# A change to a kernel

A Trainium2 kernel in Tile. Each change is traced through the code before it is run; then its result is given, and at the end why.

## The inputs

From the reference program:

~~~python
D_MODEL = 2048
BATCH = 1
SEQ = 256
DEPTH = 1
CHUNK = 64
Q_BLOCK = 128
HEAD_DIM = 128
N_SB_HEADS = 8
N_DIFF_HEADS = 4
SB_WIDTH = N_SB_HEADS * HEAD_DIM
DIFF_WIDTH = N_DIFF_HEADS * 2 * HEAD_DIM
D_MIX = SB_WIDTH + DIFF_WIDTH
IN_COLS = 3 * SB_WIDTH + 3 * DIFF_WIDTH
ROPE_THETA = 10000.0
N_GROUPS = 4
EXPERTS_PER_GROUP = 8
N_EXPERTS = N_GROUPS * EXPERTS_PER_GROUP
D_EXPERT = 512
TOP_K_INNER = 2
NORM_EPS = 1e-6
NEG_INF = -1e30
kernel_name = "hybrid_stickbreak_diffattn_hmoe"
_drawn_inputs = setup_inputs
def setup_inputs(seed: int = 0) -> dict:
    key = jax.random.key(seed)
    ks = jax.random.split(key, 20)
    f32 = jnp.float32
    nrm = lambda k, shape, sc: (jax.random.normal(k, shape, f32) * sc)
    return {
        "x": nrm(ks[0], (BATCH, SEQ, D_MODEL), 1.0),
        "attn_norm_gain": 1.0 + nrm(ks[1], (DEPTH, D_MODEL), 0.02),
        "w_in": nrm(ks[2], (DEPTH, D_MODEL, IN_COLS), D_MODEL ** -0.5),
        "sb_norm_gain": 1.0 + nrm(ks[3], (DEPTH, HEAD_DIM), 0.02),
        "diff_lambda_q1": nrm(ks[4], (DEPTH, HEAD_DIM), 0.1),
        "diff_lambda_k1": nrm(ks[5], (DEPTH, HEAD_DIM), 0.1),
        "diff_lambda_q2": nrm(ks[6], (DEPTH, HEAD_DIM), 0.1),
        "diff_lambda_k2": nrm(ks[7], (DEPTH, HEAD_DIM), 0.1),
        "diff_subln_gain": 1.0 + nrm(ks[8], (DEPTH, 2 * HEAD_DIM), 0.02),
        "w_out": nrm(ks[9], (DEPTH, D_MIX, D_MODEL), D_MIX ** -0.5),
        "ffn_norm_gain": 1.0 + nrm(ks[10], (DEPTH, D_MODEL), 0.02),
        "w_group_router": nrm(ks[11], (DEPTH, D_MODEL, N_GROUPS), D_MODEL ** -0.5),
        "b_group_router": nrm(ks[12], (DEPTH, N_GROUPS), 0.01),
        "w_expert_router": nrm(ks[13], (DEPTH, D_MODEL, N_EXPERTS), D_MODEL ** -0.5),
        "b_expert_router": nrm(ks[14], (DEPTH, N_EXPERTS), 0.01),
        "w_gate": nrm(ks[15], (DEPTH, N_EXPERTS, D_MODEL, D_EXPERT), D_MODEL ** -0.5),
        "w_up": nrm(ks[16], (DEPTH, N_EXPERTS, D_MODEL, D_EXPERT), D_MODEL ** -0.5),
        "w_down": nrm(ks[17], (DEPTH, N_EXPERTS, D_EXPERT, D_MODEL), D_EXPERT ** -0.5),
        "final_norm_gain": 1.0 + nrm(ks[18], (D_MODEL,), 0.02),
    }
def setup_inputs(seed=0):
    import zlib
    import numpy as np
    out = dict(_drawn_inputs(seed))
    spreads = {}
    factors = {'diff_lambda_q1': 3.294,
     'diff_subln_gain': 10.604,
     'b_group_router': 14.504,
     'b_expert_router': 22.578,
     'final_norm_gain': 8.046,
     'sb_norm_gain': 6.074,
     'ffn_norm_gain': 4.51}
    for name, (base, spread) in spreads.items():
        noise = np.random.default_rng([zlib.crc32(name.encode()), seed]).standard_normal(out[name].shape)
        drawn = base * np.exp(spread * noise) if base else spread * noise
        out[name] = __import__('jax').numpy.asarray(drawn.astype(out[name].dtype))
    for name, factor in factors.items():
        out[name] = (out[name] * factor).astype(out[name].dtype)
    return out
~~~

## The kernel

This version passes the check below. Parts that the changes do not touch are left out, as marked.

~~~python
import math
from collections import deque
from contextlib import ExitStack
import numpy as np
import concourse.bacc as bacc
import concourse.bass as bass
import concourse.tile as tile
from concourse import mybir
from concourse._compat import with_exitstack
from concourse.bass import ds
from concourse.bass_utils import run_bass_kernel_spmd
F32 = mybir.dt.float32
F32R = mybir.dt.float32r
BF = mybir.dt.bfloat16
I32 = mybir.dt.int32
AF = mybir.ActivationFunctionType
OP = mybir.AluOpType
AX = mybir.AxisListType
PSUM = bass.MemoryType.PSUM
P = 128
T = 256
D = 2048
KC = D // P
NB = 4
HD = 128
NSB, NDF = 8, 4
NG, EG, NE = 4, 8, 32
F = 512
C = 64
NWARM, NKEEP = 16, 9
NA, NBR, NCR = 8, 5, 6
EPS = 1e-6
NEG = -1e30
LAM_INIT = 0.8 - 0.6 * math.exp(-0.3 * 0)
CHUNK = 64
def _layout(*cols):
    at, lo = {}, 0
    for n, w in cols:
        at[n] = (lo, lo + w)
        lo += w
    return at, lo
_C1, _W1 = _layout(("ident", P), ("iota", P), ("eiota", NE))
_C2, _W2 = _layout(("mstrict", P), ("mchunk", P))
_C3, _W3 = _layout(("cos", T), ("sin", T))
_C4, _W4 = _layout(("tri", P), ("wt4", 2 * NG))
def _constants():
    cs = [np.zeros((P, w), np.float32) for w in (_W1, _W2, _W3, _W4)]
    def put(name, a):
        for c, at in zip(cs, (_C1, _C2, _C3, _C4)):
            if name in at:
                c[:, at[name][0]:at[name][1]] = np.asarray(a, np.float32)
    i = np.arange(P)
    put("ident", np.eye(P))
    put("iota", np.broadcast_to(np.arange(1, P + 1), (P, P)))
    put("tri", i[:, None] < i[None, :])
    put("eiota", np.broadcast_to(np.arange(NE), (P, NE)))
    put("wt4", np.broadcast_to(np.tile(np.arange(NG, 0, -1), 2), (P, 2 * NG)))
    put("mstrict", np.where(i[None, :] < i[:, None], 0.0, NEG))
    put("mchunk", np.where(i[None, :] // CHUNK <= i[:, None] // CHUNK, 0.0, NEG))
    half = HD // 2
    inv = (np.float32(1.0) / np.power(np.float32(10000.0),
                                      np.arange(half, dtype=np.float32) / np.float32(half))).astype(np.float32)
    ang = np.arange(T, dtype=np.float32)[:, None] * inv[None, :]
    put("cos", np.tile(np.cos(ang).T, (2, 1)))
    put("sin", np.tile(np.sin(ang).T, (2, 1)))
    return cs
@with_exitstack
def block_kernel(ctx: ExitStack, tc: tile.TileContext, a: dict, out: bass.AP):
    nc = tc.nc
    sync, act, dve, pe, pool = nc.sync, nc.scalar, nc.vector, nc.tensor, nc.gpsimd
    scale = 1.0 / math.sqrt(HD)
    con = ctx.enter_context(tc.tile_pool(name="con", bufs=1))
    ring_a = ctx.enter_context(tc.tile_pool(name="ring_a", bufs=NA))
    def slot(pl):
        return pl.tile([P, 2048], F32, tag="slot", name="slot")
    s_attn = ExitStack()
    s_p1 = ExitStack()
    xt = s_p1.enter_context(tc.tile_pool(name="xt", bufs=1))
    wsp = s_p1.enter_context(tc.tile_pool(name="wsp", bufs=3))
    acc_ps = s_p1.enter_context(tc.tile_pool(name="acc_ps", bufs=4, space=PSUM))
    at = s_attn.enter_context(tc.tile_pool(name="at", bufs=2))
    at_ps = s_attn.enter_context(tc.tile_pool(name="at_ps", bufs=4, space=PSUM))
    smallp = con.tile([P, 2 * KC + 3], F32, name="smallp")
    act.dma_start(smallp, a["gains"])
    ga, gsb, gdf = smallp[:, :KC], smallp[:, KC:KC + 1], smallp[:, KC + 1:KC + 3]
    gfp = smallp[:, KC + 3:]
    c1 = con.tile([P, _W1], F32, name="c1")
    c2 = at.tile([P, _W2], F32, name="c2", bufs=1)
    x2 = con.tile([P, 2, D], F32, name="x2")
    rbias = con.tile([P, NG + NE], F32, name="rbias")
    def K(name):
        lo, hi = _C1[name] if name in _C1 else _C2[name]
        return (c1 if name in _C1 else c2)[:, lo:hi]
    ident = K("ident")
    xTf = [slot(ring_a).rearrange("p (k t) -> p k t", k=8) for _ in range(2)]
    def quarters(name):
        h, l = [], []
        for i in range(4):
            h.append(xt.tile([P, 4, T], F32R, tag="h%d" % i, name=name + "h"))
            l.append(xt.tile([P, 4, T], F32R, tag="l%d" % i, name=name + "l"))
        return h, l
    xh, xl = quarters("x")
    def load_x(k0, k1):
        xs = xTf[k0 // 8][:, k0 % 8:k0 % 8 + k1 - k0]
        sync.dma_start(xs, a["xT"][:, k0:k1])
        for i in range(k1 - k0):
            c = k0 + i
            h, l = xh[c // 4][:, c % 4], xl[c // 4][:, c % 4]
            act.activation(h, xs[:, i], AF.Copy, scale=ga[:, c:c + 1])
            dve.scalar_tensor_tensor(l, xs[:, i], ga[:, c:c + 1], h.bitcast(F32),
                                     op0=OP.mult, op1=OP.subtract)
    half_c = con.tile([P, 8], F32, name="half_c")
    pool.memset(half_c, -0.5)
    act.activation(con.tile([P, 8], F32, name="tbl"), half_c, AF.Copy)
    def rstd_of(dst, ss, n):
        dve.tensor_scalar(dst, ss, 1.0 / n, EPS, op0=OP.mult, op1=OP.add)
        pool.tensor_tensor(dst, dst, half_c[:, :dst.shape[1]], op=OP.pow)
    def ps4():
        return at_ps.tile([P, 512], F32, tag="ps", name="ps")
    rs1 = con.tile([P, 2], F32, name="rs1")
    rsb = at.tile([P, T], F32, name="rsb", bufs=1)
    cosr = at.tile([P, T], F32, name="cosr", bufs=1)
    sinr = at.tile([P, 2, T], F32, name="sinr", bufs=1)
    nlam = con.tile([P, 1], F32, name="nlam")
    ss1 = con.tile([P, 2], F32, name="ss1")
    def row_norms():
        scr = slot(ring_a)
        for t in range(2):
            act.activation(scr, x2[:, t], AF.Square, accum_out=ss1[:, t:t + 1])
        rstd_of(rs1, ss1, D)
        yield
# ... lines 132 to 139 left out
    warm = at.tile([P, 512], BF, name="warm", bufs=1)
# ... lines 141 to 144 left out
    def x_loads(t):
        sync.dma_start(x2[:, t], a["x"][t * P:(t + 1) * P])
        if t == 0:
            sync.dma_start(c1, a["consts1"])
    def more_loads():
# ... lines 150 to 162 left out
        lsum = con.tile([P, 2], F32, name="lsum")
# ... lines 164 to 166 left out
        lexp = con.tile([P, 2], F32, name="lexp")
# ... lines 168 to 171 left out
    def step():
        while bg:
            try:
                next(bg[0])
                return
            except StopIteration:
                bg.popleft()
    def unit_parts(w, u, col, split=False, pieces=1, ahead=lambda k0, k1: None):
# ... lines 180 to 186 left out
        for hf in range(2):
            wh = wsp.tile([P, 2, 512], F32R, name="wh")
            wl = wsp.tile([P, 2, 512], F32R, name="wl")
# ... lines 190 to 202 left out
    def stream(col, use, before, split=False):
        for u in range(4):
            before(u)
            first = {"pieces": 1 + (u < 2), "ahead": load_x} if col == 0 else {}
            for hf, wh, wl in unit_parts(a["w_in"], u, col, split, **first):
                for j in range(2):
                    use(4 * u + 2 * hf + j, wh[:, j], wl[:, j])
                step()
    def acc2():
        return [acc_ps.tile([P, 512], F32, tag="acc", name="acc") for _ in range(2)]
    def rows3(accs, lh, ll, wh, wl, start, stop, tiles=(0, 1)):
        for t in tiles:
            tt = slice(t * P, (t + 1) * P)
            pe.matmul(accs[t], lh[:, tt], wh, start=start, stop=False)
            pe.matmul(accs[t], lh[:, tt], wl, start=False, stop=False)
            pe.matmul(accs[t], ll[:, tt], wh, start=False, stop=stop)
    def project_T(col, split, before=lambda u: None):
        accs = acc2()
        def use(k, wh, wl):
            h, l = xh[k // 4][:, k % 4], xl[k // 4][:, k % 4]
            for wz, xs in ((wh, (h, l)), (wl, (h,))):
                for i in range(4):
                    o = accs[i // 2][:, (i % 2) * T:(i % 2 + 1) * T]
                    for x in xs:
                        pe.matmul(o, wz[:, i * P:(i + 1) * P], x, start=k == 0 and i % 2 == 0 and wz is wh and x is h,
                                  stop=k == KC - 1 and i % 2 == 1 and wz is wl, skip_group_check=True)
        stream(col, use, before, split)
        return [p.rearrange("p (i t) -> p i t", i=2) for p in accs]
    def rows(col, before=lambda u: None):
        accs = acc2()
        stream(col, lambda k, wh, wl: rows3(accs, xh[k // 4][:, k % 4], xl[k // 4][:, k % 4], wh, wl,
                                            k == 0, k == KC - 1), before)
        r = at.tile([P, 2, 512], F32, name="v")
        act.activation(r[:, 0], accs[0], AF.Copy, scale=rs1[:, 0:1])
        dve.tensor_scalar_mul(r[:, 1], accs[1], rs1[:, 1:2])
        return r
    def bcr(v):
        return v[:, None, :].to_broadcast([P, 2, T])
    def cols_T(accs, name):
        r = at.tile([P, 4, T], F32, name=name, bufs=2 if name == "q" else 1)
        for b in range(2):
            dve.tensor_tensor(r[:, 2 * b:2 * b + 2], accs[b], bcr(rsb), op=OP.mult)
        return r
    def rope_T(accs, name):
        r = at.tile([P, 4, T], F32, name=name, bufs=2 if name == "q" else 1)
        for b in range(2):
            o = r[:, 2 * b:2 * b + 2]
            s = at.tile([P, 2, T], F32, name="rope", bufs=1)
            dve.tensor_tensor(o, accs[b], bcr(cosr), op=OP.mult)
            for h in range(2):
                dve.tensor_tensor(s[:, h], accs[b][:, 1 - h], sinr[:, h], op=OP.mult)
            dve.tensor_add(o, o, s)
        return r.rearrange("p (a h) t -> p a h t", a=2)
    mixT = at.tile([P, KC, T], F32, name="mixT", bufs=1)
    def add_mask(p, mask):
        diag = p[:, :3 * P].rearrange("p (a b) -> p a b", a=3)[:, 0:3:2]
        dve.tensor_tensor(diag, diag, mask[:, None, :].to_broadcast([P, 2, P]), op=OP.add)
    def a_T(av):
        p = ps4()
        for i in range(3):
            pe.transpose(p[:, i * P:(i + 1) * P], av[:, i * P:(i + 1) * P], ident)
        s = at.tile([P, 3, P], F32, name="aT")
        dve.tensor_copy(s.rearrange("p a b -> p (a b)"), p[:, :3 * P])
        return s
    def normed(po, n, width):
        o = at.tile([P, n, width], F32, name="o")
        sq = at.tile([P, width], BF, name="sq", bufs=1)
        rs = at.tile([P, n], F32, name="rs")
        p3 = po.rearrange("p (a b) -> p a b", a=n)
        for i in range(n):
            act.activation(sq, p3[:, i], AF.Square, accum_out=rs[:, i:i + 1])
        rstd_of(rs, rs, width)
        dve.tensor_tensor(o, p3, rs[:, :, None].to_broadcast([P, n, width]), op=OP.mult)
        return o
    def sb_scores(q, k, c):
# ... lines 278 to 281 left out
        sg = at.tile([P, 3 * P], F32, name="sg")
        kp = at.tile([P, 3 * P], F32, name="kp")
        act.activation(kp, p[:, :3 * P], AF.Sigmoid, scale=-scale)
        act.activation(sg, p[:, :3 * P], AF.Sigmoid, scale=scale)
        r = at.tile([P, 3 * P + 1], F32, name="r")
# ... lines 287 to 292 left out
    def sb_values(po, aT, v, c, hh):
        vc = slice(c * HD, (c + 1) * HD)
        o0 = po[:, (2 * hh) * P:(2 * hh + 1) * P]
        o1 = po[:, (2 * hh + 1) * P:(2 * hh + 2) * P]
        pe.matmul(o0, aT[:, 0], v[:, 0, vc], start=True, stop=True)
        pe.matmul(o1, aT[:, 1], v[:, 0, vc], start=True, stop=False)
        pe.matmul(o1, aT[:, 2], v[:, 1, vc], start=False, stop=True)
# ... lines 300 to 318 left out
    def df_scores(q, k, hl):
# ... lines 320 to 328 left out
        for m in range(2):
            p = ps[m]
            add_mask(p, K("mchunk"))
            mx = at.tile([P, 2], F32, name="mx")
# ... lines 333 to 335 left out
            e = at.tile([P, 3 * P], F32, name="sg" if m == 0 else "kp")
            sm = at.tile([P, 2], F32, name="sm%d" % m)
# ... lines 338 to 351 left out
    def df_probs(q, k, aTs):
        a0 = df_scores(q, k, 0)
        yield
        a1 = df_scores(q, k, 1)
        yield
        yield
        aTs.append(a_T(a0))
        yield
        aTs.append(a_T(a1))
    def df_values(aT, v, hl):
        po = ps4()
        vc = slice(hl * 256, hl * 256 + 256)
        pe.matmul(po[:, :256], aT[:, 0], v[:, 0, vc], start=True, stop=True)
        pe.matmul(po[:, 256:], aT[:, 1], v[:, 0, vc], start=True, stop=False)
        pe.matmul(po[:, 256:], aT[:, 2], v[:, 1, vc], start=False, stop=True)
        return normed(po, 2, 256)
    def df_mix(o, h):
        pt = ps4()
        for f in range(2):
            for t in range(2):
                i = 2 * f + t
                pe.transpose(pt[:, i * P:(i + 1) * P], o[:, t, f * P:(f + 1) * P], ident)
        for f in range(2):
            dve.tensor_scalar(mixT[:, NSB + 2 * h + f], pt[:, f * 256:(f + 1) * 256],
                              gdf[:, f:f + 1], 1.0 - LAM_INIT, op0=OP.mult, op1=OP.mult)
    def df_out(aTs, v, h):
        o0 = df_values(aTs[0], v, 0)
        yield
        o1 = df_values(aTs[1], v, 1)
        yield
        df_mix(o0, h)
        yield
        df_mix(o1, h + 1)
    def drain():
        while bg:
            step()
    for g in range(2):
        c0 = g * 512
        if g == 0:
# ... lines 391 to 393 left out
            def before(u):
                if u > 1:
                    x_loads(u - 2)
                if u == 3:
                    next(norms)
            def before_v(u):
                if u % 2 == 0:
                    next(more, None)
# ... lines 402 to 404 left out
            q, k = cols_T(qa, "q"), cols_T(ka, "k")
        else:
            q = cols_T(project_T(c0, False), "q")
            ka = project_T(1024 + c0, False)
            drain()
            k = cols_T(ka, "k")
        v = rows(2048 + c0, before_v if g == 0 else lambda u: None)
        for hp in range(2):
            bg.append(sb_pair(q, k, v, 2 * hp, 4 * g + 2 * hp))
    for g in range(2):
        c0 = 3072 + g * 512
        q = rope_T(project_T(c0, True), "q")
        ka = project_T(c0 + 1024, True)
        drain()
        k = rope_T(ka, "k")
        aTs = []
        bg.append(df_probs(q, k, aTs))
        v = rows(c0 + 2048)
        drain()
        bg.append(df_out(aTs, v, 2 * g))
    mh, ml = quarters("m")
    def mix_split(q):
        for c in range(0, 4, 2):
            src = mixT[:, 4 * q + c:4 * q + c + 2]
            act.activation(mh[q][:, c:c + 2], src, AF.Copy)
            dve.tensor_sub(ml[q][:, c:c + 2], src, mh[q][:, c:c + 2].bitcast(F32))
    def out_part(q, b, tick=(step, step)):
        accs = acc2()
        for hf, wh, wl in unit_parts(a["w_out"], q, b * 512):
            for j in range(2):
                c = 2 * hf + j
                rows3(accs, mh[q][:, c], ml[q][:, c], wh[:, j], wl[:, j], c == 0, c == 3)
            tick[hf]()
        return accs
    def add_part(b, accs):
        for t in range(2):
            xb = x2[:, t, b * 512:(b + 1) * 512]
            dve.tensor_tensor(xb, xb, accs[t], op=OP.add)
    mix_split(0)
# ... lines 444 to 449 left out
                    mix_split(3)
                if q < 2:
                    mix_split(q + 1)
        if q == 1:
            s_attn.close()
    s_rt = ExitStack()
    hpl = ctx.enter_context(tc.tile_pool(name="hpl", bufs=1, reuse_waits="tile", side="right"))
    ring_b = ctx.enter_context(tc.tile_pool(name="ring_b", bufs=NBR, reuse_waits="tile", side="right"))
    rt = s_rt.enter_context(tc.tile_pool(name="rt", bufs=1, reuse_waits="tile"))
    rt_ps = s_rt.enter_context(tc.tile_pool(name="rt_ps", bufs=1, space=PSUM, reuse_waits="tile"))
    hp_ = hpl.tile([P, 2, KC, P], F32, name="hp")
    wr = rt.tile([P, KC, NG + NE], F32, name="wr")
    c4 = rt.tile([P, _W4], F32, name="c4")
    sync.dma_start(wr, a["w_router"])
    sync.dma_start(c4, a["consts4"])
    dve.tensor_tensor(wr, wr, gfp[:, :, None].to_broadcast([P, KC, NG + NE]), op=OP.mult)
    ss2 = con.tile([P, 2, NB], F32, name="ss2")
    lg = rt_ps.tile([P, 2, NG + NE], F32, name="lg")
    def pt2():
        return rt_ps.tile([P, 512], F32, tag="pt", name="pt", bufs=2)
    hTs = {}
    def norm_T(b, t):
        sq = rt.tile([P, 512], BF, name="sq2")
        act.activation(sq, x2[:, t, b * 512:(b + 1) * 512], AF.Square, accum_out=ss2[:, t, b:b + 1])
        pt = pt2()
        for i in range(4):
            pe.transpose(pt[:, i * P:(i + 1) * P], x2[:, t, b * 512 + i:(b + 1) * 512:4], ident)
        hT = rt.tile([P, 4, P], F32, name="hrT", bufs=2)
        act.activation(hT.rearrange("p a b -> p (a b)"), pt, AF.Copy)
        hTs[b, t] = hT
    def logits(b, t):
        for i in range(4):
            c = 4 * b + i
            pe.matmul(lg[:, t], hTs[b, t][:, i], wr[:, c], start=c == 0 and t == 0, stop=c == KC - 1 and t == 1,
                      skip_group_check=True)
    def gained(b):
        gf = rt.tile([P, 512], F32, name="gf")
        sync.dma_start(gf, a["ffn_gain"][:, b * 512:(b + 1) * 512].to_broadcast([P, 512]))
        for t in range(2):
            dve.tensor_tensor(hp_[:, t, 4 * b:4 * b + 4],
                              x2[:, t, b * 512:(b + 1) * 512].rearrange("p (q k) -> p k q", k=4),
                              gf.rearrange("p (q k) -> p k q", k=4), op=OP.mult)
    def tick0(b):
        if b > 1:
            logits(b - 2, 0)
            logits(b - 2, 1)
            gained(b - 2)
    def tick1(b):
        if b:
            norm_T(b - 1, 0)
            norm_T(b - 1, 1)
    for b in range(NB - 1):
        add_part(b, out_part(3, b, (lambda: tick0(b), lambda: tick1(b))))
    accs = acc2()
    parts = list(unit_parts(a["w_out"], 3, (NB - 1) * 512))
    for t in range(2):
        for hf, wh, wl in parts:
            for j in range(2):
                c = 2 * hf + j
# ... lines 509 to 511 left out
            elif hf == 0:
                logits(NB - 2, 0)
                logits(NB - 2, 1)
        xb = x2[:, t, (NB - 1) * 512:]
        dve.tensor_tensor(xb, xb, accs[t], op=OP.add)
    norm_T(NB - 1, 0)
    norm_T(NB - 1, 1)
    logits(NB - 1, 0)
    logits(NB - 1, 1)
    gained(NB - 2)
    gained(NB - 1)
    wps = pt2()
    for _ in range(NKEEP):
        pe.matmul(wps[:, :T], ident, hTs[NB - 1, 1][:, :2], start=True, stop=True)
    rst = con.tile([P, 2], F32, name="rst")
    sst = con.tile([P, 2], F32, name="sst")
    dve.tensor_reduce(sst, ss2, axis=AX.X, op=OP.add)
    rstd_of(rst, sst, D)
    def small(name, *shape, dt=F32, pl=rt):
        return pl.tile([P] + list(shape), dt, name=name)
    def bc(v, n):
        return v[:, :, None].to_broadcast([P, v.shape[1], n])
    L = small("L", 2, NG + NE)
    for t in range(2):
        dve.scalar_tensor_tensor(L[:, t], lg[:, t], rst[:, t:t + 1], rbias, op0=OP.mult, op1=OP.add)
    LG = L[:, :, :NG]
# ... lines 538 to 544 left out
    ge = small("ge", 2, NG)
    dve.tensor_tensor(ex4, e8, em[:, :, :, None].to_broadcast([P, 2, NG, EG]), op=OP.subtract)
    dve.tensor_tensor(ge, LG, bc(gm, NG), op=OP.subtract)
    act.activation(ex, ex, AF.Exp)
    key = small("key", 2, NG)
    dve.tensor_tensor(key, LG, bc(gm, NG), op=OP.is_ge)
    dve.tensor_tensor(key, key, c4[:, P:].rearrange("p (t n) -> p t n", t=2), op=OP.mult)
    km = small("km", 2)
    dve.tensor_reduce(km, key, axis=AX.X, op=OP.max)
    oh = small("oh", 2, NG)
    dve.tensor_tensor(oh, key, bc(km, NG), op=OP.is_equal)
    es = small("es", 2 * NG)
    dve.tensor_reduce(es, ex, axis=AX.X, op=OP.add)
    act.activation(ge, ge, AF.Exp)
    dve.reciprocal(es, es)
    dve.tensor_tensor(es, es, oh.rearrange("p t g -> p (t g)"), op=OP.mult)
    pr = small("pr", 2, NE)
    dve.tensor_tensor(pr.rearrange("p t (g e) -> p (t g) e", g=NG), ex, bc(es, EG), op=OP.mult)
# ... lines 563 to 569 left out
    dve.tensor_copy(tf, ti[:, :, :2])
    ohs = [small("oh%d" % i, 2, NE) for i in range(2)]
    for i in range(2):
        dve.tensor_tensor(ohs[i], K("eiota")[:, None, :].to_broadcast([P, 2, NE]),
                          tf[:, :, i:i + 1].to_broadcast([P, 2, NE]), op=OP.is_equal)
    M = small("M", 2, NE, dt=BF)
    dve.tensor_tensor(M, ohs[0], ohs[1], op=OP.add)
# ... lines 577 to 580 left out
    prk = pt2()
    pe.matmul(prk[:, :NE], trib, M[:, 0], start=True, stop=True)
    pe.matmul(prk[:, NE:2 * NE], oneb, M[:, 0], start=True, stop=False)
    pe.matmul(prk[:, NE:2 * NE], trib, M[:, 1], start=False, stop=True)
    pe.matmul(prk[:, 2 * NE:3 * NE], oneb, M[:, 0], start=True, stop=False)
    pe.matmul(prk[:, 2 * NE:3 * NE], oneb, M[:, 1], start=False, stop=True)
    r1 = small("r1", 2, NE, pl=con)
    dve.scalar_tensor_tensor(r1, prk[:, :2 * NE].rearrange("p (t e) -> p t e", t=2), 1.0, M,
                             op0=OP.add, op1=OP.mult)
    cw = small("cw", 2, NE, pl=con)
    nmax_i = small("nmax_i", 1, dt=I32, pl=con)
    def weights():
        gs = small("gs", 2)
# ... lines 594 to 603 left out
        for i in range(2):
            dve.tensor_tensor(ohs[i], ohs[i], w2[:, :, i:i + 1].to_broadcast([P, 2, NE]), op=OP.mult)
        dve.tensor_tensor(cw, ohs[0], ohs[1], op=OP.add)
        nmax = small("nmax", 1)
        dve.tensor_reduce(nmax, prk[:, 2 * NE:3 * NE], axis=AX.X, op=OP.max)
        dve.tensor_copy(nmax_i, nmax)
    S0 = con.tile([P, 2, P], F32, name="S0")
    for t in range(2):
        for i in range(2):
            dve.tensor_scalar(S0[:, t, C * i:C * i + C], K("iota")[:, :C], r1[:, t, i:i + 1],
                              rst[:, t:t + 1], op0=OP.is_equal, op1=OP.mult)
    weights()
    s_rt.close()
    s_p1.close()
    ring_c = ctx.enter_context(tc.tile_pool(name="ring_c", bufs=3, reuse_waits="tile"))
    ring_d = ctx.enter_context(tc.tile_pool(name="ring_d", bufs=NCR - 3, reuse_waits="tile"))
    wk = ctx.enter_context(tc.tile_pool(name="wk", bufs=1, reuse_waits="tile"))
    m_ps = ctx.enter_context(tc.tile_pool(name="m_ps", bufs=2, space=PSUM, reuse_waits="tile"))
    gu_ps = ctx.enter_context(tc.tile_pool(name="gu_ps", bufs=1, space=PSUM, reuse_waits="tile"))
    y_ps = ctx.enter_context(tc.tile_pool(name="y_ps", bufs=4, space=PSUM, reuse_waits="tile"))
    order = [ring_b] * NBR + [ring_c] * 2 + [ring_a] * 4 + [ring_c] + [ring_a] * (NA - 4) + [ring_d] * (NCR - 3)
    units = [0]
    def next_slot():
        units[0] += 1
        return slot(order[(units[0] - 1) % len(order)])
    def unit(src, view=lambda s: s):
        s = view(next_slot())
        sync.dma_start(s, src)
        return s
    def ps_m():
        return m_ps.tile([P, 512], F32, tag="m", name="m")
    def ps_y():
        return y_ps.tile([P, 512], F32, tag="y", name="y")
    def mm(*args, **flags):
        tc.keep_in_program_order(pe.matmul(*args, **flags))
    def transpose(dst, src):
        tc.keep_in_program_order(pe.transpose(dst, src, ident))
    def gather_mat(sels):
        S = wk.tile([P, 2, P], F32, tag="oh", name="S")
        for lo, io, rcol, _ in sels:
            for t in range(2):
                dve.tensor_scalar(S[:, t, lo:lo + io.shape[1]], io, rcol(t), rst[:, t:t + 1],
                                  op0=OP.is_equal, op1=OP.mult)
        return S
    def scatter_mat(sels, fill=None):
        cS = wk.tile([P, 2, P], F32, tag="oh", name="cS")
        for lo, io, rcol, wcol in sels:
            for t in range(2):
                dve.tensor_scalar(cS[:, t, lo:lo + io.shape[1]], io, rcol(t), wcol(t),
                                  op0=OP.is_equal, op1=OP.mult)
        if fill:
            dve.memset(cS[:, :, fill:], 0.0)
        p = ps_m()
        for t in range(2):
            transpose(p[:, t * P:(t + 1) * P], cS[:, t])
        cT = wk.tile([P, 2, P], F32R, name="cT", bufs=2)
        ws = wk.tile([P, 1], F32, name="ws", bufs=2)
        dve.tensor_reduce(ws, p[:, :2 * P], axis=AX.X, op=OP.add)
        dve.tensor_scalar(cT.rearrange("p a b -> p (a b)"), p[:, :2 * P], 0.0, None, op0=OP.not_equal)
        return cT, ws
    def gather(S, b, parts=1):
        hT = wk.tile([P, 4, P], F32, name="hT", bufs=4)
        n = 4 // parts
        for j in range(parts):
            p = ps_m()[:, :n * P]
            for i in range(n):
                for t in range(2):
                    mm(p[:, i * P:(i + 1) * P], hp_[:, t, 4 * b + j * n + i], S[:, t],
                       start=t == 0, stop=t == 1)
            d = hT[:, j * n:(j + 1) * n].rearrange("p a b -> p (a b)")
            if (b + j) % 2:
                act.activation(d, p, AF.Copy)
            else:
                dve.tensor_copy(d, p)
        return hT
    def hidden(pg, pu):
        sg = wk.tile([P, F], F32, name="sg")
        act.activation(sg, pg, AF.Silu)
        dve.tensor_tensor(sg, sg, pu, op=OP.mult)
        return sg
    def hidden_T(sg):
        p = ps_m()
        for i in range(4):
            transpose(p[:, i * P:(i + 1) * P], sg[:, i * P:(i + 1) * P])
        hid = wk.tile([P, 4, P], F32, name="hid", bufs=2)
        act.activation(hid.rearrange("p a b -> p (a b)"), p, AF.Copy)
        return hid
    def weighted(cT, py, n):
        yh = wk.tile([P, 512], F32R, name="yh", bufs=2)
        yl = wk.tile([P, 512], F32R, name="yl", bufs=2)
        ws = cT[1][:, 0:1]
        act.activation(yh[:, :n], py[:, :n], AF.Copy, scale=ws)
        dve.scalar_tensor_tensor(yl[:, :n], py[:, :n], ws, yh[:, :n].bitcast(F32), op0=OP.mult, op1=OP.subtract)
        return yh, yl
    def scatter(cT, parts, n0, n1, bank):
        n = n1 - n0
        for t in range(2):
            p = bank(t)
            for z in parts:
                mm(p[:, :n], cT[0][:, t], z[:, :n], start=z is parts[0], stop=z is parts[1])
            xb = x2[:, t, n0:n1]
            dve.tensor_tensor(xb, xb, p[:, :n], op=OP.add)
    def gate_up(ps, lhs, w, e, b):
        src = w[e:e + 2, b * 512:(b + 1) * 512].rearrange("e (p k) f -> e p k f", k=4)
        if e == 0 and b < 4:
            ws = [next_slot().rearrange("p (e k f) -> p e k f", e=2, k=2) for _ in range(2)]
            for j in range(2):
                sync.dma_start(ws[j], src[:, :, 2 * j:2 * j + 2].rearrange("e p k f -> p e k f"))
            part = lambda i, kk: ws[kk // 2][:, i, kk % 2]
        else:
            ws = [unit(src[i], lambda s: s.rearrange("p (k f) -> p k f", k=4)) for i in range(2)]
            part = lambda i, kk: ws[i][:, kk]
        for kk in range(4):
            for i in range(2):
                mm(ps[C * i:C * i + C], lhs[:, kk, C * i:C * i + C], part(i, kk),
                   start=b == 0 and kk == 0, stop=b == 3 and kk == 3)
    fss = wk.tile([P, 2, 2 * NB], F32, name="fss")
    frs = wk.tile([P, 2], F32, name="frs")
    gfin = [None]
    fo = [None, None]
    g4 = wk.tile([NB, 512], F32, name="g4")
    sync.dma_start(g4, a["final_gain"])
    def final_gain(b):
        p = ps_m()
        mm(p, ident[:NB, b:b + 1].to_broadcast([NB, P]), g4, start=True, stop=True)
        act.activation(gfin[0][:, b * 512:(b + 1) * 512], p, AF.Copy)
    def final_block(n0, n1, i):
        s = slice(n0, n1)
        for t in range(2):
            act.activation(fo[t][:, s], x2[:, t, s], AF.Square, accum_out=fss[:, t, i:i + 1])
        if n0 < 1536:
            for t in range(2):
                dve.tensor_tensor(fo[t][:, s], x2[:, t, s], gfin[0][:, s], op=OP.mult)
    def final_store(n):
        dve.tensor_reduce(frs, fss[:, :, :n], axis=AX.X, op=OP.add)
        rstd_of(frs, frs, D)
        r = [frs[:, t:t + 1] for t in range(2)]
        def scaled(t, n0, n1):
            dve.tensor_scalar_mul(fo[t][:, n0:n1], fo[t][:, n0:n1], r[t])
        def last(t):
            dve.scalar_tensor_tensor(fo[t][:, 1536:], x2[:, t, 1536:], r[t], gfin[0][:, 1536:],
                                     op0=OP.mult, op1=OP.mult)
        def store(q, t, n0, n1):
            q.dma_start(out[t * P:(t + 1) * P, n0:n1], fo[t][:, n0:n1])
        act.activation(fo[1][:, :1024], fo[1][:, :1024], AF.Copy, scale=r[1])
        scaled(0, 0, 512)
        store(sync, 0, 0, 512)
        scaled(0, 512, 1024)
        store(sync, 0, 512, 1024)
        store(act, 1, 0, 1024)
        scaled(0, 1024, 1536)
        last(0)
        store(sync, 0, 1024, D)
        scaled(1, 1024, 1536)
        last(1)
        store(sync, 1, 1024, D)
    def sels_of(e):
        return [(C * i, K("iota")[:, :C], lambda t, i=i: r1[:, t, e + i:e + i + 1],
                 lambda t, i=i: cw[:, t, e + i:e + i + 1]) for i in range(2)]
    hT = [None] * 4
    done = []
    def scatter_done(bs):
        if done:
            cT, py = done[0]
            for b in bs:
                scatter(cT, weighted(cT, py[b], 512), b * 512, b * 512 + 512, lambda t: ps_y())
            if 3 in bs:
                done.pop(0)
    def gates(e, gather_first):
        pg = gu_ps.tile([P, F], F32, name="pg")
        pu = gu_ps.tile([P, F], F32, name="pu")
        for b in range(4):
            if gather_first is not None:
                hT[b] = gather(gather_first, b, 2 if e == 0 else 1)
            gate_up(pg, hT[b], a["w_gate"], e, b)
        scatter_done((0, 1))
        cT = scatter_mat(sels_of(e))
        if e == NE - 2:
            gfin[0] = next_slot()
            for b in range(NB):
                final_gain(b)
        for b in range(4):
            gate_up(pu, hT[b], a["w_up"], e, b)
        return cT, hidden(pg, pu)
    def between(sg, S):
        scatter_done((2, 3))
        if S is not None:
            hT[0], hT[1] = gather(S, 0), gather(S, 1)
        hid = hidden_T(sg)
        if S is not None:
            hT[2], hT[3] = gather(S, 2), gather(S, 3)
        return hid
    def down(e, cT, hid):
        py = [ps_y() for _ in range(NB)]
        for k in range(4):
            ws = [unit(a["w_down"][e + i, k * P:(k + 1) * P]) for i in range(2)]
            for nb in range(NB):
                for i in range(2):
                    mm(py[nb][C * i:C * i + C], hid[:, k, C * i:C * i + C],
                       ws[i][:, nb * 512:(nb + 1) * 512], start=k == 0, stop=k == 3)
        done.append((cT, py))
    def down_cols(e, cT, hid, cuts):
        wds = []
        for n0, n1 in cuts:
            n = n1 - n0
            wds.append([unit(a["w_down"][e + i, :, n0:n1].rearrange("(k p) n -> p k n", p=P),
                             lambda s: s[:, :4 * n].rearrange("p (k n) -> p k n", k=4)) for i in range(2)])
        fo[0], fo[1] = next_slot(), next_slot()
        py = []
        def finish(j):
            n0, n1 = cuts[j]
            scatter(cT, weighted(cT, py[j], n1 - n0), n0, n1,
                    lambda t: gu_ps.tile([P, F], F32, name="pu" if j % 2 else "pg") if t else ps_m())
            final_block(n0, n1, j)
        for j, (n0, n1) in enumerate(cuts):
            py.append(ps_y())
            for k in range(4):
                for i in range(2):
                    mm(py[j][C * i:C * i + C, :n1 - n0], hid[:, k, C * i:C * i + C],
                       wds[j][i][:, k], start=k == 0, stop=k == 3)
            if j:
                finish(j - 1)
        finish(len(cuts) - 1)
    for e in range(0, NE - 2, 2):
        cT, sg = gates(e, None if e else S0)
        down(e, cT, between(sg, gather_mat(sels_of(e + 2))))
    cT, sg = gates(NE - 2, None)
    hid = between(sg, None)
    cuts = [(0, 512), (512, 1024), (1024, 1536), (1536, 1920), (1920, D)]
    down_cols(NE - 2, cT, hid, cuts)
    final_store(len(cuts))
    n_max = nc.values_load(nmax_i[0:1, 0:1], min_val=0, max_val=T)
    with tc.If(n_max > C):
        cnt = wk.tile([P, 1], F32, name="cnt")
        dve.memset(cnt, 0.0)
        with tc.For_i(0, NE, 1) as ev:
            sel = wk.tile([P, NE], F32, name="sel")
            dve.tensor_scalar(sel, K("eiota"), cnt, None, op0=OP.is_equal)
            rc = wk.tile([P, 2], F32, name="rc")
            wc = wk.tile([P, 2], F32, name="wc")
            sc = wk.tile([P, NE], F32, name="sc")
# ... lines 845 to 850 left out
            for sh, n in ((C, P), (P, T - C - P)):
                dve.tensor_scalar_add(rc, rc, -float(sh))
                sels = [(0, K("iota")[:, :n], lambda t: rc[:, t:t + 1], lambda t: wc[:, t:t + 1])]
                cT = scatter_mat(sels, n if n < P else None)
                S = gather_mat(sels)
                if n < P:
                    dve.memset(S[:, :, n:], 0.0)
                pg = gu_ps.tile([P, F], F32, name="pg")
                pu = gu_ps.tile([P, F], F32, name="pu")
                hT = [gather(S, b) for b in range(4)]
                for ps, w in ((pg, a["w_gate"]), (pu, a["w_up"])):
                    for b in range(4):
                        ws = slot(ring_a)
                        sync.dma_start(ws, w[ds(ev, 1), b * 512:(b + 1) * 512]
                                       .rearrange("o (p k) f -> p (o k f)", k=4))
                        for kk in range(4):
                            mm(ps, hT[b][:, kk], ws[:, kk * F:(kk + 1) * F],
                               start=b == 0 and kk == 0, stop=b == 3 and kk == 3)
                hid = hidden_T(hidden(pg, pu))
                py = [ps_y() for _ in range(NB)]
                for k in range(4):
                    ws = slot(ring_a)
                    sync.dma_start(ws, a["w_down"][ds(ev, 1), k * P:(k + 1) * P]
                                   .rearrange("o p d -> p (o d)"))
                    for nb in range(NB):
                        mm(py[nb], hid[:, k], ws[:, nb * 512:(nb + 1) * 512],
                           start=k == 0, stop=k == 3)
                for nb in range(NB):
                    scatter(cT, weighted(cT, py[nb], 512), nb * 512, nb * 512 + 512, lambda t: ps_m())
        gfin[0], fo[0], fo[1] = (slot(ring_a) for _ in range(3))
        for b in range(NB):
            final_gain(b)
            final_block(b * 512, (b + 1) * 512, b)
        final_store(NB)
def _arrays(i):
    def c(a):
        return np.ascontiguousarray(a)
    x = np.asarray(i["x"]).reshape(T, D)
    w = {n: np.asarray(v) for n, v in i.items()}
    c1, c2, c3, c4 = _constants()
    return {
        "x": c(x),
        "xT": c(x.reshape(T, KC, P).transpose(2, 1, 0)),
        "gains": c(np.concatenate([w["attn_norm_gain"].reshape(KC, P).T, w["sb_norm_gain"].reshape(HD, 1),
                                   w["diff_subln_gain"].reshape(2, P).T,
                                   w["ffn_norm_gain"].reshape(NB, P, 4).transpose(1, 0, 2).reshape(P, KC)], 1)),
        "w_in": c(w["w_in"].reshape(D, 6144)),
        "lam_q1": c(w["diff_lambda_q1"].reshape(1, HD)),
        "lam_k1": c(w["diff_lambda_k1"].reshape(1, HD)),
        "lam_q2": c(w["diff_lambda_q2"].reshape(1, HD)),
        "lam_k2": c(w["diff_lambda_k2"].reshape(1, HD)),
        "w_out": c(w["w_out"].reshape(D, D)),
        "ffn_gain": c(w["ffn_norm_gain"].reshape(1, D)),
        "w_router": c(np.concatenate([w["w_group_router"].reshape(NB, P, 4, NG),
                                      w["w_expert_router"].reshape(NB, P, 4, NE)], 3)
                      .transpose(1, 0, 2, 3).reshape(P, KC, NG + NE)),
        "b_group": c(w["b_group_router"].reshape(1, NG)),
        "b_expert": c(w["b_expert_router"].reshape(1, NE)),
        "w_gate": c(w["w_gate"].reshape(NE, D, F)),
        "w_up": c(w["w_up"].reshape(NE, D, F)),
        "w_down": c(w["w_down"].reshape(NE, F, D)),
        "final_gain": c(w["final_norm_gain"].reshape(NB, 512)),
        "consts1": c1,
        "consts2": c2,
# ... lines 915 to 917 left out
def kernel(**inputs):
    arrays = _arrays(inputs)
    nc = bacc.Bacc("TRN2", target_bir_lowering=False, num_devices=1, dynamic_dma_scratch_size=1024)
    aps = {n: nc.dram_tensor("in_" + n, v.shape, mybir.dt.from_np(v.dtype), kind="ExternalInput").ap()
           for n, v in arrays.items()}
    out = nc.dram_tensor("out_0_dram", (T, D), F32, kind="ExternalOutput").ap()
    with tile.TileContext(nc) as tc:
        block_kernel(tc, aps, out)
    r = run_bass_kernel_spmd(nc, [{"in_" + n: v for n, v in arrays.items()}], core_ids=[0])
    return r.results[0]["out_0_dram"].reshape(1, T, D)
~~~

## The check

Each version is built for the chip and then run in the instruction-level simulator with its race detector on. The run must end, and the outputs must be finite and agree with the reference within bounds. A version can fail by a data race, a semaphore race, a deadlock, NaN or inf, wrong values, a read of memory that it has not written, or a refusal by the build. The simulator fills memory that was never written with NaN and refuses most reads of bytes that still belong to an earlier tile. Tile gives a tile its slot at its first write; tiles of one tag take their slots in the order in which the code first writes them, while other ready work may be reordered; a deadlock over slots is found when the kernel is built.

## Change 1, to the kernel above

~~~diff
--- before.py
+++ after.py
@@ -28,7 +28,7 @@
 F = 512
 C = 64
 NWARM, NKEEP = 16, 9
-NA, NBR, NCR = 8, 5, 6
+NA, NBR, NCR = 8, 6, 6
 EPS = 1e-6
 NEG = -1e30
 LAM_INIT = 0.8 - 0.6 * math.exp(-0.3 * 0)
@@ -80,10 +80,11 @@
     acc_ps = s_p1.enter_context(tc.tile_pool(name="acc_ps", bufs=4, space=PSUM))
     at = s_attn.enter_context(tc.tile_pool(name="at", bufs=2))
     at_ps = s_attn.enter_context(tc.tile_pool(name="at_ps", bufs=4, space=PSUM))
-    smallp = con.tile([P, 2 * KC + 3], F32, name="smallp")
+    smallp = con.tile([P, 3 * KC + 3], F32, name="smallp")
     act.dma_start(smallp, a["gains"])
     ga, gsb, gdf = smallp[:, :KC], smallp[:, KC:KC + 1], smallp[:, KC + 1:KC + 3]
-    gfp = smallp[:, KC + 3:]
+    gfp = smallp[:, KC + 3:2 * KC + 3]
+    gfn = smallp[:, 2 * KC + 3:]
     c1 = con.tile([P, _W1], F32, name="c1")
     c2 = at.tile([P, _W2], F32, name="c2", bufs=1)
     x2 = con.tile([P, 2, D], F32, name="x2")
@@ -453,11 +454,10 @@
         if q == 1:
             s_attn.close()
     s_rt = ExitStack()
-    hpl = ctx.enter_context(tc.tile_pool(name="hpl", bufs=1, reuse_waits="tile", side="right"))
+    ring_h = ctx.enter_context(tc.tile_pool(name="ring_h", bufs=3, reuse_waits="tile", side="right"))
     ring_b = ctx.enter_context(tc.tile_pool(name="ring_b", bufs=NBR, reuse_waits="tile", side="right"))
     rt = s_rt.enter_context(tc.tile_pool(name="rt", bufs=1, reuse_waits="tile"))
     rt_ps = s_rt.enter_context(tc.tile_pool(name="rt_ps", bufs=1, space=PSUM, reuse_waits="tile"))
-    hp_ = hpl.tile([P, 2, KC, P], F32, name="hp")
     wr = rt.tile([P, KC, NG + NE], F32, name="wr")
     c4 = rt.tile([P, _W4], F32, name="c4")
     sync.dma_start(wr, a["w_router"])
@@ -482,18 +482,10 @@
             c = 4 * b + i
             pe.matmul(lg[:, t], hTs[b, t][:, i], wr[:, c], start=c == 0 and t == 0, stop=c == KC - 1 and t == 1,
                       skip_group_check=True)
-    def gained(b):
-        gf = rt.tile([P, 512], F32, name="gf")
-        sync.dma_start(gf, a["ffn_gain"][:, b * 512:(b + 1) * 512].to_broadcast([P, 512]))
-        for t in range(2):
-            dve.tensor_tensor(hp_[:, t, 4 * b:4 * b + 4],
-                              x2[:, t, b * 512:(b + 1) * 512].rearrange("p (q k) -> p k q", k=4),
-                              gf.rearrange("p (q k) -> p k q", k=4), op=OP.mult)
     def tick0(b):
         if b > 1:
             logits(b - 2, 0)
             logits(b - 2, 1)
-            gained(b - 2)
     def tick1(b):
         if b:
             norm_T(b - 1, 0)
@@ -518,8 +510,6 @@
     norm_T(NB - 1, 1)
     logits(NB - 1, 0)
     logits(NB - 1, 1)
-    gained(NB - 2)
-    gained(NB - 1)
     wps = pt2()
     for _ in range(NKEEP):
         pe.matmul(wps[:, :T], ident, hTs[NB - 1, 1][:, :2], start=True, stop=True)
@@ -607,7 +597,7 @@
         nmax = small("nmax", 1)
         dve.tensor_reduce(nmax, prk[:, 2 * NE:3 * NE], axis=AX.X, op=OP.max)
         dve.tensor_copy(nmax_i, nmax)
-    S0 = con.tile([P, 2, P], F32, name="S0")
+    S0 = con.tile([P, 2, P], F32, tag="oh", name="S0")
     for t in range(2):
         for i in range(2):
             dve.tensor_scalar(S0[:, t, C * i:C * i + C], K("iota")[:, :C], r1[:, t, i:i + 1],
@@ -618,14 +608,17 @@
     ring_c = ctx.enter_context(tc.tile_pool(name="ring_c", bufs=3, reuse_waits="tile"))
     ring_d = ctx.enter_context(tc.tile_pool(name="ring_d", bufs=NCR - 3, reuse_waits="tile"))
     wk = ctx.enter_context(tc.tile_pool(name="wk", bufs=1, reuse_waits="tile"))
+    ring_e = ctx.enter_context(tc.tile_pool(name="ring_e", bufs=1, reuse_waits="tile"))
     m_ps = ctx.enter_context(tc.tile_pool(name="m_ps", bufs=2, space=PSUM, reuse_waits="tile"))
     gu_ps = ctx.enter_context(tc.tile_pool(name="gu_ps", bufs=1, space=PSUM, reuse_waits="tile"))
     y_ps = ctx.enter_context(tc.tile_pool(name="y_ps", bufs=4, space=PSUM, reuse_waits="tile"))
     order = [ring_b] * NBR + [ring_c] * 2 + [ring_a] * 4 + [ring_c] + [ring_a] * (NA - 4) + [ring_d] * (NCR - 3)
+    first = order[:NBR] + [ring_h] * 3 + order[NBR:] + [ring_e]
     units = [0]
     def next_slot():
         units[0] += 1
-        return slot(order[(units[0] - 1) % len(order)])
+        u = units[0] - 1
+        return slot(first[u] if u < len(first) else order[(u - len(first)) % len(order)])
     def unit(src, view=lambda s: s):
         s = view(next_slot())
         sync.dma_start(s, src)
@@ -639,14 +632,14 @@
     def transpose(dst, src):
         tc.keep_in_program_order(pe.transpose(dst, src, ident))
     def gather_mat(sels):
-        S = wk.tile([P, 2, P], F32, tag="oh", name="S")
+        S = con.tile([P, 2, P], F32, tag="oh", name="S")
         for lo, io, rcol, _ in sels:
             for t in range(2):
                 dve.tensor_scalar(S[:, t, lo:lo + io.shape[1]], io, rcol(t), rst[:, t:t + 1],
                                   op0=OP.is_equal, op1=OP.mult)
         return S
     def scatter_mat(sels, fill=None):
-        cS = wk.tile([P, 2, P], F32, tag="oh", name="cS")
+        cS = con.tile([P, 2, P], F32, tag="oh", name="cS")
         for lo, io, rcol, wcol in sels:
             for t in range(2):
                 dve.tensor_scalar(cS[:, t, lo:lo + io.shape[1]], io, rcol(t), wcol(t),
@@ -668,16 +661,32 @@
             p = ps_m()[:, :n * P]
             for i in range(n):
                 for t in range(2):
-                    mm(p[:, i * P:(i + 1) * P], hp_[:, t, 4 * b + j * n + i], S[:, t],
-                       start=t == 0, stop=t == 1)
-            d = hT[:, j * n:(j + 1) * n].rearrange("p a b -> p (a b)")
-            if (b + j) % 2:
-                act.activation(d, p, AF.Copy)
-            else:
-                dve.tensor_copy(d, p)
+                    c = 4 * b + j * n + i
+                    src = hp_[t][:, c] if hp_ else x2[:, t, c * P:(c + 1) * P]
+                    mm(p[:, i * P:(i + 1) * P], src, S[:, t], start=t == 0, stop=t == 1)
+            c = 4 * b + j * n
+            dve.tensor_tensor(hT[:, j * n:(j + 1) * n], p.rearrange("p (a b) -> p a b", a=n),
+                              (gfp if hp_ else gfn)[:, c:c + n, None].to_broadcast([P, n, P]), op=OP.mult)
         return hT
+    hp_, rows_ = [], []
+    def keep_rows():
+        for t in range(2):
+            hp_.append(slot(ring_h).rearrange("p (k q) -> p k q", k=KC))
+            for b in range(NB):
+                dst = hp_[t][:, 4 * b:4 * b + 4]
+                src = x2[:, t, b * 512:(b + 1) * 512].rearrange("p (q k) -> p k q", k=4)
+                if t:
+                    act.activation(dst, src, AF.Copy)
+                else:
+                    dve.tensor_copy(dst, src)
+        acts = slot(ring_h).rearrange("p (i f) -> p i f", i=4)
+        rows_.extend((acts[:, 0], acts[:, 1], acts[:NB, 2]))
+        sync.dma_start(rows_[2], a["final_gain"])
+        parts = slot(ring_e).bitcast(F32R).rearrange("p (a b n) -> p a b n", a=2, b=2)
+        y_parts.extend((parts[:, i, 0], parts[:, i, 1]) for i in range(2))
+    y_parts = []
     def hidden(pg, pu):
-        sg = wk.tile([P, F], F32, name="sg")
+        sg = rows_[0]
         act.activation(sg, pg, AF.Silu)
         dve.tensor_tensor(sg, sg, pu, op=OP.mult)
         return sg
@@ -685,12 +694,11 @@
         p = ps_m()
         for i in range(4):
             transpose(p[:, i * P:(i + 1) * P], sg[:, i * P:(i + 1) * P])
-        hid = wk.tile([P, 4, P], F32, name="hid", bufs=2)
-        act.activation(hid.rearrange("p a b -> p (a b)"), p, AF.Copy)
-        return hid
+        act.activation(rows_[1], p, AF.Copy)
+        return rows_[1].rearrange("p (a b) -> p a b", a=4)
     def weighted(cT, py, n):
-        yh = wk.tile([P, 512], F32R, name="yh", bufs=2)
-        yl = wk.tile([P, 512], F32R, name="yl", bufs=2)
+        yh, yl = y_parts[0]
+        y_parts.reverse()
         ws = cT[1][:, 0:1]
         act.activation(yh[:, :n], py[:, :n], AF.Copy, scale=ws)
         dve.scalar_tensor_tensor(yl[:, :n], py[:, :n], ws, yh[:, :n].bitcast(F32), op0=OP.mult, op1=OP.subtract)
@@ -704,8 +712,8 @@
             xb = x2[:, t, n0:n1]
             dve.tensor_tensor(xb, xb, p[:, :n], op=OP.add)
     def gate_up(ps, lhs, w, e, b):
-        src = w[e:e + 2, b * 512:(b + 1) * 512].rearrange("e (p k) f -> e p k f", k=4)
-        if e == 0 and b < 4:
+        src = w[e:e + 2, b * 512:(b + 1) * 512].rearrange("e (p k) f -> e p k f" if e else "e (k p) f -> e p k f", k=4)
+        if e == 0:
             ws = [next_slot().rearrange("p (e k f) -> p e k f", e=2, k=2) for _ in range(2)]
             for j in range(2):
                 sync.dma_start(ws[j], src[:, :, 2 * j:2 * j + 2].rearrange("e p k f -> p e k f"))
@@ -721,11 +729,9 @@
     frs = wk.tile([P, 2], F32, name="frs")
     gfin = [None]
     fo = [None, None]
-    g4 = wk.tile([NB, 512], F32, name="g4")
-    sync.dma_start(g4, a["final_gain"])
     def final_gain(b):
         p = ps_m()
-        mm(p, ident[:NB, b:b + 1].to_broadcast([NB, P]), g4, start=True, stop=True)
+        mm(p, ident[:NB, b:b + 1].to_broadcast([NB, P]), rows_[2], start=True, stop=True)
         act.activation(gfin[0][:, b * 512:(b + 1) * 512], p, AF.Copy)
     def final_block(n0, n1, i):
         s = slice(n0, n1)
@@ -776,6 +782,8 @@
             if gather_first is not None:
                 hT[b] = gather(gather_first, b, 2 if e == 0 else 1)
             gate_up(pg, hT[b], a["w_gate"], e, b)
+        if e == 0:
+            keep_rows()
         scatter_done((0, 1))
         cT = scatter_mat(sels_of(e))
         if e == NE - 2:
@@ -893,14 +901,14 @@
         "xT": c(x.reshape(T, KC, P).transpose(2, 1, 0)),
         "gains": c(np.concatenate([w["attn_norm_gain"].reshape(KC, P).T, w["sb_norm_gain"].reshape(HD, 1),
                                    w["diff_subln_gain"].reshape(2, P).T,
-                                   w["ffn_norm_gain"].reshape(NB, P, 4).transpose(1, 0, 2).reshape(P, KC)], 1)),
+                                   w["ffn_norm_gain"].reshape(NB, P, 4).transpose(1, 0, 2).reshape(P, KC),
+                                   w["ffn_norm_gain"].reshape(KC, P).T], 1)),
         "w_in": c(w["w_in"].reshape(D, 6144)),
         "lam_q1": c(w["diff_lambda_q1"].reshape(1, HD)),
         "lam_k1": c(w["diff_lambda_k1"].reshape(1, HD)),
         "lam_q2": c(w["diff_lambda_q2"].reshape(1, HD)),
         "lam_k2": c(w["diff_lambda_k2"].reshape(1, HD)),
         "w_out": c(w["w_out"].reshape(D, D)),
-        "ffn_gain": c(w["ffn_norm_gain"].reshape(1, D)),
         "w_router": c(np.concatenate([w["w_group_router"].reshape(NB, P, 4, NG),
                                       w["w_expert_router"].reshape(NB, P, 4, NE)], 3)
                       .transpose(1, 0, 2, 3).reshape(P, KC, NG + NE)),
~~~

### Trace

1. Hunks, in the diff's order.
- `NBR` 5 to 6: `ring_b` gets a sixth 8192-byte slot, and `order` one more entry.
- `smallp` gains 16 columns, with `gfn` after `gfp`.
- `hpl` becomes `ring_h`, three slots; `hp_` as a tile goes.
- `gained` and its calls go, with the `gf` tile and its load.
- `S0`, `S` and `cS` share tag "oh" in `con`.
- `ring_e` has one slot; a list `first` steers the first units.
- `gather` reads `x2` or `hp_` and applies the gain while evacuating PSUM.
- `keep_rows` makes `hp_[0]`, `hp_[1]`, `acts` and `parts`.
- `sg`, `hid`, `yh`, `yl` and `g4` move into those tiles.
- `gate_up` reads expert pair 0 weights in `(k p)` order.
- `gates` calls `keep_rows` at e == 0; host arrays follow.

2. Gains. `smallp` has 3*16+3 = 51 columns. The host concatenates 16+1+2+16+16 = 51. `gfp` is columns 19 to 34 and `gfn` 35 to 50. `gfp[p, 4b+k]` is gain[512b+4p+k]; `gfn[p, c]` is gain[128c+p]. The load `act.dma_start(smallp, a["gains"])` writes both. Closed.

3. Index agreement for pair 0. Do the rows of the gathered data match the weights? `x2[:, t, c * P:(c + 1) * P]` with c = 4b+k puts model column 512b+128k+p on partition p. The view `"e (k p) f -> e p k f"` puts weight row 512b+128k+p on partition p at k. They agree, and `gfn[:, c]` carries the same index. For later pairs `hp_[t][:, 4b+k, q]` is x2 column 512b+4q+k, the weight view is `(p k)`, and the gain is `gfp`. They agree too.

4. Evacuation. `dve.tensor_tensor(hT[...], p.rearrange(...), ...to_broadcast([P, n, P]))` has one PSUM tensor input and one SBUF input, and writes SBUF float32. The Trainium skill's PSUM page allows at most one PSUM tensor input on VectorE, so it is legal. With parts = 2, n = 2: c is 4b, then 4b+2, inside 16 columns.

5. Does `x2` change before pair 0 has used its old rows? `keep_rows()` comes after the four gathers of e = 0 and before `scatter_done((0, 1))`, for which `done` is empty at e = 0. The first `scatter` into `x2` is at e = 2. Those writes follow the copies in code, and Tile orders write after read. The value kept is the pre-expert one. Closed.

6. Tag "oh", one slot. `S0` is last read by the gathers of e = 0; `cS` is written after, read by the transposes; then `gather_mat` for e = 2, read in `between`; then `cS` again. Each tile's last reader is before the next tile's first write in code, and none of them needs the next. In the conditional part `scatter_mat` ends its use of `cS` before `gather_mat`. Closed.

7. Units of the first pair. `order` has 6+2+4+1+4+3 = 20 entries. `first` is `[ring_b]*6 + [ring_h]*3`, then 14 entries of `order[6:]`, then `ring_e`: 24. Pair 0 takes 8 for gate, 8 for up, 8 for down: 24 as well. After that `order[(u - 24) % 20]` starts at `ring_b`.

8. `ring_e`: `parts = slot(ring_e)` is called in `keep_rows`, ahead of unit 23, which also takes `ring_e`. Does `parts` hold the only slot first? A slot is given at first write. `parts` is first written in `weighted`, reached at e = 2 through `scatter_done`, after unit 23 was loaded and read by `down(0)`. So unit 23 goes first and `parts` follows its release. Closed.

9. `ring_h`: the same question with its three slots. Gate for e = 0 runs b = 0 to 3, two `next_slot()` each. Units 0 to 5 (b = 0, 1, 2) take `ring_b`. Units 6 and 7 (b = 3) take `ring_h` slots 0 and 1. That is all eight gate units, so the third `ring_h` entry, unit 8, is not a gate unit.

10. Next in code is `keep_rows()`. `hp_[0]` is written at once by `dve.tensor_copy(dst, src)`: it takes slot 2. `hp_[1]` is written by `act.activation(dst, src, AF.Copy)`: it waits for unit 6 or 7, released when the b = 3 gate matmuls end. `acts` is written by `sync.dma_start(rows_[2], a["final_gain"])`: it takes the other. All three slots now hold long-lived tiles.

11. Then the up loop: `gate_up(pu, hT[b], a["w_up"], e, b)` at b = 0 calls `next_slot()` with u = 8, and `first[8]` is `ring_h`. Its first write is `sync.dma_start(ws[j], ...)`, after the three writes of step 10, and tiles of one tag are first written in code order. It needs one of the three slots back.

12. Can any be released? `hp_[0]` and `hp_[1]` are read by `gather(S, b)` inside `between`, for S of e = 2 up to e = 30. `acts` is written by `hidden` after the up matmuls and read by `hidden_T` and `final_gain`. Could a gather run ahead? `mm` wraps `tc.keep_in_program_order`, so PE must first run `mm(ps[C * i:...], lhs[:, kk, ...], part(i, kk), ...)` for `pu`, b = 0, which reads unit 8. The load of unit 8 waits for a release, the release for later matmuls, those for the up matmul, and it for unit 8. The cycle holds for each of the three slots on any schedule.

13. Would unit 8 take its slot before `hp_[0]`? The call site `if e == 0: keep_rows()` precedes the up loop, so writes of unit 8 come after in code. Same-tag order rules out the exchange.

14. Space, in bytes per partition for the expert phase. Rings: 8+6+3+3+3+1 = 24 slots, 196608. `con`: `x2` 16384, `c1` 1152, `smallp` 224 padded, oh 1024, `r1` and `cw` 512, `rbias` 160, about a dozen 32-byte tiles, near 19850. `wk`: `hT` 8192, `cT` 2048, `ws` 64, `fss` 64, `frs` 32, conditional tiles about 400, near 10800. Total near 227260, against 224 KiB less the 1024-byte scratch, 228352. It seems to fit by about 1 KiB, though parts of `weights` and `more_loads` are left out. The router phase holds 16 KiB more on the right, less `gf`; its total cannot be formed exactly, since parts of `rt` and `unit_parts` are left out.

15. Remaining: `acts[:NB, 2]` is loaded with the [4, 512] gain before `final_gain`. `hidden` and `hidden_T` use different quarters of `acts`. `y_parts.reverse()` alternates two pairs, and Tile tracks their reuse. The host removes `ffn_gain` together with its only printed reader.

16. Weighing. The slot cycle of steps 9 to 12 is met on every schedule, in the first expert pair: six `ring_b` slots shift the third `ring_h` unit past `keep_rows`. Space is the only rival and appears to fit narrowly. The forecast is a deadlock over the slots of `ring_h`, found when the kernel is built.

Verdict before the run: it deadlocks (chance of passing: 4 in 100).

### Result

The version deadlocked.

~~~text
DeadlockException: Deadlock detected!
Tile slot_4486 (needed by I-4487, InstDMACopy from kernel.py::624) is waiting for a slot of tag 'slot' (without tag= or offset=, a tile's tag is its name) of pool 'ring_a' (bufs=8); all of that tag's slots are held by slot_4260, slot_4271, slot_4272, slot_4283, slot_4356, slot_4358, slot_4368, slot_4370.
Tile cS_4474 (needed by I-4475, InstTensorScalarPtr from kernel.py::645) is waiting for a slot of tag 'oh' of pool 'con' (bufs=1); all of that tag's slots are held by S_4297.
Tile slot_4247 (needed by I-4249, InstDMACopy from kernel.py::719) is waiting for a slot of tag 'slot' (without tag= or offset=, a tile's tag is its name) of pool 'ring_h' (bufs=3); all of that tag's slots are held by slot_4222, slot_4227, slot_4232.
Tile slot_4442 (needed by I-4443, InstDMACopy from kernel.py::624) is waiting for a slot of tag 'slot' (without tag= or offset=, a tile's tag is its name) of pool 'ring_c' (bufs=3); all of that tag's slots are held by slot_4248, slot_4259, slot_4284.
Tile slot_4617 (needed by I-4618, InstDMACopy from kernel.py::624) is waiting for a slot of tag 'slot' (without tag= or offset=, a tile's tag is its name) of pool 'ring_d' (bufs=3); all of that tag's slots are held by slot_4380, slot_4382, slot_4392.
Tile slot_4639 (needed by I-4640, InstDMACopy from kernel.py::624) is waiting for a slot of tag 'slot' (without tag= or offset=, a tile's tag is its name) of pool 'ring_b' (bufs=6); all of that tag's slots are held by slot_4406, slot_4408, slot_4418, slot_4420, slot_4430, slot_4432.
If the tiles on a line above must be live at the same time, raise bufs= for their tag or give some of them another tag.
  line 932, in kernel: with tile.TileContext(nc) as tc:
~~~

## Trying a fix

Steps 9 to 12 found this. `slot_4247`, needed by `I-4249`, is unit 8 of the up weights; its three holders in `ring_h`, `slot_4222`, `slot_4227` and `slot_4232`, are `hp_[0]`, `hp_[1]` and `acts`. `keep_rows()` must follow the up loop's last use of unit 8.

~~~diff
--- before.py
+++ after.py
@@ -783,6 +783,4 @@
                 hT[b] = gather(gather_first, b, 2 if e == 0 else 1)
             gate_up(pg, hT[b], a["w_gate"], e, b)
-        if e == 0:
-            keep_rows()
         scatter_done((0, 1))
         cT = scatter_mat(sels_of(e))
@@ -793,4 +791,6 @@
         for b in range(4):
             gate_up(pu, hT[b], a["w_up"], e, b)
+        if e == 0:
+            keep_rows()
         return cT, hidden(pg, pu)
     def between(sg, S):
~~~

Units 6, 7 and 8 now take `ring_h` first and are released by gate and up matmuls that need nothing from `keep_rows`. The three kept tiles follow, before `hidden` reads `rows_`. The up loop uses finished `hT` tiles, and `x2` is unchanged until e = 2. No slot or byte is added. The remaining risk is space: the expert phase has about 1 KiB to spare, and the router total rests partly on left-out lines. Chance of passing: 85 in 100.

The patched version was refused by the build.

~~~text
ValueError: Unable to balance aps with more than 3 dims for APs slot_4135 and in_w_gate with shapes [128, 4, 1, 512] and [128, 2, 2, 512]; aps [[2048, 128], [512, 4], [1, 1], [1, 512]] and [[512, 128], [1048576, 2], [65536, 2], [1, 512]]
  Generated at kernel.py:719
  line 932, in kernel: with tile.TileContext(nc) as tc:
~~~

### A second try, on top of the first

The slot deadlock is gone, so the first cause and patch held; a fault it hid now shows. The message names `slot_4135` and `in_w_gate` at kernel.py:719, the `sync.dma_start(ws[j], ...)` of `gate_up` for `e == 0`. The change gave that branch the view `"e (k p) f -> e p k f"`. In it k steps 128 rows, 128 * 512 = 65536 elements, so k and f no longer merge as they do under `(p k)`, where k steps one row of 512. With partition step 512 and expert step 1048576, the source has four separate dimensions against a limit of three. `w_up` takes the same line, so both need the cure. A repair can drop one dimension from each DMA while keeping the row order that `x2` and `gfn` need; one DMA per expert does so and leaves `part` and the slot layout alone.

~~~diff
--- before.py
+++ after.py
@@ -717,5 +717,6 @@
             ws = [next_slot().rearrange("p (e k f) -> p e k f", e=2, k=2) for _ in range(2)]
             for j in range(2):
-                sync.dma_start(ws[j], src[:, :, 2 * j:2 * j + 2].rearrange("e p k f -> p e k f"))
+                for i in range(2):
+                    sync.dma_start(ws[j][:, i], src[i][:, 2 * j:2 * j + 2])
             part = lambda i, kk: ws[kk // 2][:, i, kk % 2]
         else:
~~~

Each load becomes [128, 2, 512] on both sides, with source steps 512, 65536 and 1, so three dimensions suffice. The two loads fill disjoint halves of one slot, and the matmuls wait for the half they read. Slots stay at two per call, so the count of 24 and the order in `ring_h` are unchanged. `down_cols` already loads a three-dimensional `(k p)` view. Narrow space and a later fault not yet reached remain as risks. Chance of passing: 87 in 100.

The patched version passed the check.

The run confirms both patches: with `keep_rows()` behind the up loop and one load per expert, the build and the simulated run pass, though the patched version was not run on a chip. The patch cures both faults and keeps the six `ring_b` slots. It gives up the place of the row copies ahead of the up loop, and doubles pair 0's gate and up loads from 16 DMAs to 32. The first try's "must follow the up loop's last use of unit 8" asks too much: by the rule of first writes it is enough that the load of unit 8 comes before `keep_rows()` in code. No other place needs mending.

## Why change 1 failed

The rule, from the statement of the check, is that a tile takes its slot at its first write, in code order within a tag. Before the change `hp_` had its own pool, so no streamed unit could queue behind it.

The build's message gives a second rule: a DMA whose access patterns need more than three dimensions is refused. The old `(p k)` view let k and f merge.

On a chip. The build stops while the instructions are being ordered, so no program exists and nothing reaches a chip.

The trace in hindsight. Steps 9 to 12 decided the deadlock and hold: `ring_b` takes six of the eight gate units, and the third `ring_h` entry falls to the first up trip, behind `keep_rows`. Step 13 rightly ruled out a swap of the first writes.

The trace missed the second fault. Step 3 checked that the rows of the `(k p)` view match the gathered rows, but not how many dimensions its load needs. So step 16's "Space is the only rival" is not true.

Step 14 left the space open because `weights`, `more_loads` and `unit_parts` are partly left out. The patched version keeps `NBR` = 6 and the same pools, so the space does fit. It also keeps the tag "oh", the `ring_e` tile and the gain columns, which supports steps 2, 6 and 8.

To carry over. When streamed loads and long-lived tiles share one tag of a ring, count the units up to the point where the long-lived tiles are first written, and check that every streamed unit meant for that ring comes before it, or can still get a slot whose release does not wait for that unit. A changed ring size such as `NBR` used as a slice bound can move one unit past that point. When the view of a DMA's source changes, also count the dimensions that no longer merge.
